# A change to a kernel

A Trainium2 kernel in Tile for eight cores. Each change is traced through the code before it is run; then its result is given, and at the end why.

## The inputs

From the reference program:

~~~python
D_MODEL = 1024
BATCH = 1
SEQ = 512
DEPTH = 2
HEAD_DIM = 64
BLOCK = 128
A_GROUPS = ((128, 1), (512, 4), (2048, 16))
A_HEADS = 8
A_TOTAL_HEADS = len(A_GROUPS) * A_HEADS
B_Q_HEADS = 8
B_KV_HEADS = 2
B_WINDOW = 128
C_HEADS = 8
C_Q_RANK = 256
C_KV_RANK = 128
C_NOPE = 64
C_ROPE = 32
C_V = 64
ROPE_BASE = 10000.0
REL_BUCKETS = 32
REL_MAX_DIST = 2048
N_REL_HEADS = A_TOTAL_HEADS + B_Q_HEADS
N_BRANCH = 3
BRANCH_WIDTH = 512
D_FF = 2816
CONV_WIDTH = 3
ALPHA = (2 * DEPTH) ** 0.25
BETA = (8 * DEPTH) ** -0.25
LN_EPS = 1e-5
RMS_EPS = 1e-6
NEG = -1e30
A_QKV_COLS = len(A_GROUPS) * 3 * A_HEADS * HEAD_DIM
B_Q_COLS = B_Q_HEADS * HEAD_DIM
B_KV_COLS = 2 * B_KV_HEADS * HEAD_DIM
C_DQ_COLS = C_Q_RANK
C_DKV_COLS = C_KV_RANK + C_ROPE
GATE_COLS = N_BRANCH * D_MODEL
D_IN = IN_SPLITS[-1] + GATE_COLS
kernel_name = "hybrid_dilated_swa_mla_convglu_block"
_drawn_inputs = setup_float32
def setup_float32(seed: int = 0) -> dict:
    key = jax.random.key(0)
    ks = jax.random.split(key, 20)
    f32 = jnp.float32
    nrm = lambda k, shape, scale: jax.random.normal(k, shape, f32) * scale
    return {
        'x': jax.random.normal(ks[0], (BATCH, SEQ, D_MODEL), f32),
        'rel_table': nrm(ks[1], (REL_BUCKETS, N_REL_HEADS), 0.2),
        'w_in': nrm(ks[2], (DEPTH, D_MODEL, D_IN), D_MODEL ** -0.5),
        'b_gate': nrm(ks[3], (DEPTH, GATE_COLS), 0.01),
        'sinks': nrm(ks[4], (DEPTH, B_Q_HEADS), 0.5),
        'q_norm_g': 1.0 + nrm(ks[5], (DEPTH, C_Q_RANK), 0.05),
        'kv_norm_g': 1.0 + nrm(ks[6], (DEPTH, C_KV_RANK), 0.05),
        'w_uq': nrm(ks[7], (DEPTH, C_Q_RANK, C_HEADS * (C_NOPE + C_ROPE)), C_Q_RANK ** -0.5),
        'w_ukv': nrm(ks[8], (DEPTH, C_KV_RANK, C_HEADS * (C_NOPE + C_V)), C_KV_RANK ** -0.5),
        'w_branch': nrm(ks[9], (DEPTH, N_BRANCH, BRANCH_WIDTH, D_MODEL), BRANCH_WIDTH ** -0.5 * BETA),
        'w_out': nrm(ks[10], (DEPTH, D_MODEL, D_MODEL), D_MODEL ** -0.5 * BETA),
        'ln1_g': 1.0 + nrm(ks[11], (DEPTH, D_MODEL), 0.05),
        'ln1_b': nrm(ks[12], (DEPTH, D_MODEL), 0.01),
        'w_ffn_up': nrm(ks[13], (DEPTH, D_MODEL, 2 * D_FF), D_MODEL ** -0.5),
        'conv_w': nrm(ks[14], (DEPTH, CONV_WIDTH, 2 * D_FF), CONV_WIDTH ** -0.5),
        'conv_b': nrm(ks[15], (DEPTH, 2 * D_FF), 0.01),
        'w_ffn_down': nrm(ks[16], (DEPTH, D_FF, D_MODEL), D_FF ** -0.5 * BETA),
        'ln2_g': 1.0 + nrm(ks[17], (DEPTH, D_MODEL), 0.05),
        'ln2_b': nrm(ks[18], (DEPTH, D_MODEL), 0.01),
    }
def setup_float32(seed=0):
    import zlib
    import numpy as np
    out = dict(_drawn_inputs(seed))
    spreads = {}
    factors = {'rel_table': 8.0,
     'b_gate': 8.0,
     'sinks': 8.0,
     'q_norm_g': 8.0,
     'kv_norm_g': 8.0,
     'w_uq': 2.96,
     'ln1_b': 3.887,
     'conv_b': 8.0,
     'ln2_b': 4.029}
    for name, (base, spread) in spreads.items():
        noise = np.random.default_rng([zlib.crc32(name.encode()), seed]).standard_normal(out[name].shape)
        drawn = base * np.exp(spread * noise) if base else spread * noise
        out[name] = __import__('jax').numpy.asarray(drawn.astype(out[name].dtype))
    for name, factor in factors.items():
        out[name] = (out[name] * factor).astype(out[name].dtype)
    return out
def setup_inputs():
    return {k: jnp.asarray(v).astype(jnp.bfloat16) for k, v in setup_float32(0).items()}
~~~

## The kernel

This version passes the check below. Parts that the changes do not touch are left out, as marked.

~~~python
import math
import ml_dtypes
import numpy as np
import concourse.bass as bass
from concourse import mybir
BF = mybir.dt.bfloat16
F32 = mybir.dt.float32
HF = mybir.dt.float16
A = mybir.AluOpType
AF = mybir.ActivationFunctionType
AX = mybir.AxisListType.X
G = [list(range(8))]
NEG = -1e30
ALPHA = 4.0 ** 0.25
# ... lines 15 to 25 left out
def _onehot():
    def block(n, valid, dist):
        d = np.arange(n) - 127
        oh = np.zeros((33, n), np.float32)
        ok = valid(d)
        b = _t5_bucket(np.maximum(dist(d), 0))
        for j in range(n):
            oh[b[j] if ok[j] else 32, j] = 1.0
        return oh
# ... lines 35 to 39 left out
def kernel(tc, ins, outs):
    nc = tc.nc
    bf = ml_dtypes.bfloat16
    pid = nc.partition_id()
    sync, vec, act, pool, pe = nc.sync, nc.vector, nc.scalar, nc.gpsimd, nc.tensor
# ... lines 45 to 55 left out
    cst_np = np.concatenate([ident_np, np.ones((128, 128), np.float32), perm_np.reshape(128, 512), causal_T, causal_Q,
                             np.full((128, 128), NEG, np.float32), 16.0 * ident_np], 1).astype(bf)
    cst_d = nc.inline_tensor(cst_np, name="cst_bf")
    oh_d = nc.inline_tensor(oh_np.astype(bf), name="cst_oh")
# ... lines 60 to 64 left out
    rope_k_d = nc.inline_tensor(rope_k, name="cst_rk")
    rope_q = np.concatenate([np.ones((64, 512), np.float32), np.concatenate([cos, cos], 1).T, np.concatenate([-sin, sin], 1).T], 0)
    rope_q_d = nc.inline_tensor(np.ascontiguousarray(rope_q), name="cst_rq")
    mask4_np = (p[:, None] % 4 == np.arange(4)[None, :]).astype(np.float32) / 16
    mask4_d = nc.inline_tensor(mask4_np, name="cst_m4")
    scratch = nc.dram_tensor("toep", [128, L], BF)
    with tc.sbuf_pool(name="cst", bufs=1) as cp, tc.sbuf_pool(name="wgt", bufs=1) as wp, \
            tc.sbuf_pool(name="sb", bufs=1) as sb, tc.psum_pool(name="ps", bufs=1) as pp:
        BUFS = {"a": 5, "o": 1, "g": 2}
        def psum(name, tag="a"):
            return pp.tile([128, 512], F32, name=name, tag=tag, bufs=BUFS[tag])
        def bcast(ap2, n):
            return ap2.unsqueeze(2).to_broadcast([ap2.shape[0], ap2.shape[1], n])
        def after(dma, ins):
            tc.add_manual_dep(dma.ins, ins.ins.name,
                              mybir.DependencyInfo(mybir.DependencyClass.Sync, mybir.DependencyReason.DATA), reason="load turn")
        def order(later, earlier):
            if later is not None and earlier is not None:
                tc.add_manual_dep(later.ins, earlier.ins.name,
                                  mybir.DependencyInfo(mybir.DependencyClass.NoSync, mybir.DependencyReason.DATA), reason="engine turn")
        cst = cp.tile([128, cst_np.shape[1]], BF, name="cst")
        sync.dma_start(out=cst[:, 0:256], in_=cst_d[:, 0:256])
        ident = cst[:, 0:128]
        ones = cst[:, 128:256]
        perm = cst[:, 256:768].rearrange("p (b i) -> p b i", b=4)
        cauT = cst[:, 768:896]
        cauQ = cst[:, 896:1024]
        negt = cst[:, 1024:1152]
        id16 = cst[:, 1152:1280]
        inv_n = cp.tile([128, 1], BF, name="inv_n")[:]
        vec.memset(inv_n, 1.0 / 1024.0)
        xnat = sb.tile([128, 4, 1024], BF, name="xnat", tag="ev")
# ... lines 97 to 106 stand in the diff
            for h in range(2):
                ld(out=t[:, 4 * h:4 * h + 4, :], in_=src[:, 4 * h:4 * h + 4, :])
            return t
        def load_in(l, js):
            src = ins["w_in"][l].rearrange("(k p) n -> p k n", p=128)
            a = lambda g, w: g * 1536 + w * 512 + pid * 64
            bq = 4608 + pid * 64
            bk = 5120 + (pid // 4) * 64
            bv = 5248 + (pid // 4) * 64
            wt = []
            cols = ((a(0, 0), a(1, 0)), (a(0, 1), a(1, 1)), (a(2, 0), bq), (a(2, 1), bk),
                                          (a(0, 2), bv), (a(1, 2), a(2, 2)))
            for j in js:
                c0, c1 = cols[j]
                t = wp.tile([128, 8, 128], BF, name=f"w_t{j}")
                ld(out=t[:, :, 0:64], in_=src[:, :, bass.ds(c0, 64)])
                ld(out=t[:, :, 64:128], in_=src[:, :, bass.ds(c1, 64)])
                wt.append(t)
            return wt
        def load_gate(l):
            src = ins["w_in"][l].rearrange("(k p) n -> p k n", p=128)
            wg = []
            for b in range(3):
                t = wp.tile([128, 8, 128], BF, name=f"w_g{b}")
                ld(out=t[:], in_=src[:, :, bass.ds(5792 + b * 1024 + pid * 128, 128)])
                wg.append(t)
            return wg
        def load_cu(l):
            wuq = wp.tile([128, 2, 128], BF, name="w_uq")
            ld(out=wuq[:, :, 0:96], in_=ins["w_uq"][l].rearrange("(k p) n -> p k n", p=128)[:, :, bass.ds(pid * 96, 96)])
            wukv = wp.tile([128, 128], BF, name="w_ukv")
            ld(out=wukv[:], in_=ins["w_ukv"][l][:, bass.ds(pid * 128, 128)])
            return wuq, wukv
        def load_br(l):
            wb = wp.tile([128, 3, 8, 128], BF, name="w_br")
            src = ins["w_branch"][l].rearrange("b (h d) n -> d b h n", d=64)
            for hf in range(2):
                for b in range(3):
                    ld(out=wb[64 * hf:64 * hf + 64, b, :, :], in_=src[:, b, :, bass.ds(pid * 128, 128)])
            wo = wp.tile([128, 8, 128], BF, name="w_o")
            ld(out=wo[:], in_=ins["w_out"][l].rearrange("(k p) n -> p k n", p=128)[:, :, bass.ds(pid * 128, 128)])
            return wb, wo
        def load_u(l):
            wu = wp.tile([128, 8, 704], BF, name="w_u")
            src = ins["w_ffn_up"][l].rearrange("(k p) n -> p k n", p=128)
            for h in range(2):
                ld(out=wu[:, :, 352 * h:352 * h + 352], in_=src[:, :, bass.ds(pid * 352 + 2816 * h, 352)])
            return wu
        def load_d(l):
            wd = wp.tile([128, 3, 1024], BF, name="w_d")
# ... lines 157 to 212 stand in the diff
            for tb in range(4):
                pe.matmul(ps[:, 128 * tb:128 * tb + 128], lhsT=xnat[:, tb, 128 * k:128 * k + 128], rhs=ident,
                          start=(tb == 0), stop=(tb == 3), skip_group_check=True)
            if k % 2:
                vec.tensor_copy(xT[:, k, :], ps[:])
            else:
                act.copy(xT[:, k, :], ps[:])
        xres = sb.tile([128, 512], F32, name="xres", tag="xres")
        pool.tensor_copy(xres[:], xT[:, bass.ds(pid, 1), :].rearrange("p o t -> p (o t)"))
        rtb = cp.tile([33, 4, 128], BF, name="rtb")
        vec.tensor_copy(rtb[:], rt[:].unsqueeze(2).to_broadcast([33, 4, 128]))
        tv = cp.tile([128, L], BF, name="tv")
        for g in range(4):
            o0, o1 = int(oh_off[g]), int(oh_off[g + 1])
            ps = psum("ps_tv", "g")
            pe.matmul(ps[:, 0:o1 - o0], lhsT=rtb[:, g, :], rhs=oh[:, o0:o1], start=True, stop=True)
# ... lines 229 to 232 left out
        for g in range(4):
            t = cp.tile([128, widths[g]], BF, name=f"bT{g}")
            src = bass.AP(scratch[:, :].tensor, int(oh_off[g]) + 127, [[L - 1, 128], [1, widths[g]]])
            pool.dma_start(out=t[:], in_=src)
            bT.append(t)
        pm = cp.tile([128, 70], F32, name="pm")
        pmc = cp.tile([128, 48], F32, name="pmc")
        pmh = cp.tile([128, 6], F32, name="pmh")
        pmch = cp.tile([128, 48], F32, name="pmch")
        pmb = cp.tile([128, 64], BF, name="pmb")
        vgb = cp.tile([128, 2, 16, 2], BF, name="vgb")
        dgc = {}
        gbo = cp.tile([128, 2, 2, 2], F32, name="gbo")
        def diag(eng, l, hf):
            if l not in dgc:
                dgc[l] = cp.tile([128, 2, 9, 128], HF, name="dgc")
            c0 = 12 * (2 * l + hf)
            return eng.tensor_tensor(dgc[l][:, hf, :, :], ident.unsqueeze(1).to_broadcast([128, 9, 128]),
                              bcast((pmch if hf else pmc)[:, c0:c0 + 9], 128), op=A.mult)
        def corr_rows(dst, l, which, parts, turn_):
            ps = psum("ps_cr", "g")
            off = 0
            for w, c0, c1 in parts:
                for k in range(8):
                    i_ = pe.matmul(ps[0:2, off:off + c1 - c0], lhsT=vgb[:, which, 8 * l + k, :], rhs=w[:, k, c0:c1],
                              start=(k == 0), stop=(k == 7), skip_group_check=True)
                    order(i_, turn_)
                off += c1 - c0
            act.copy(dst, ps[0:2, 0:off])
        def params_a():
            ps = psum("ps_pm", "g")
            pe.matmul(ps[:, 0:70], lhsT=prA[:], rhs=ident[0:70, 0:70], start=True, stop=True)
            vec.tensor_copy(pm[:], ps[:, 0:70])
            vec.tensor_scalar(pmh[:], ps[:, 64:70], 0.5, None, op0=A.mult)
            vec.tensor_copy(pmb[:], ps[:, 0:64])
            for l in range(2):
                for w_ in range(2):
                    for i in range(2):
                        pool.tensor_copy(gbo[:, l, w_, i:i + 1], pm[:, bass.ds(pid + 32 * w_ + 16 * i + 8 * l, 1)])
            vec.tensor_copy(vgb[:, :, :, 0], pmb[:].rearrange("p (w s k) -> p w s k", w=2, s=2)[:, :, 0, :])
            vec.tensor_copy(vgb[:, :, :, 1], pmb[:].rearrange("p (w s k) -> p w s k", w=2, s=2)[:, :, 1, :])
        def params_b(turn_):
            ps = psum("ps_pm", "g")
            i_ = pe.matmul(ps[:, 0:48], lhsT=prB[:], rhs=ident[0:48, 0:48], start=True, stop=True)
            order(i_, turn_)
            vec.tensor_copy(pmc[:], ps[:, 0:48])
            vec.tensor_scalar(pmch[:], ps[:, 0:48], 0.5, None, op0=A.mult)
        col = lambda i: pm[:, i:i + 1]
        bQ = []
        def build_bq():
            for g in range(4):
                wide = widths[g] == 256
                t = cp.tile([128, 512 if wide else 128], BF, name=f"bQ{g}")
                ps = psum("ps_bq", "g")
                pe.matmul(ps[:, 0:128], lhsT=bT[g][:, 0:128], rhs=ident, start=True, stop=True)
                if wide:
                    pe.matmul(ps[:, 128:256], lhsT=bT[g][:, 128:256], rhs=ident, start=True, stop=True)
# ... lines 290 to 295 left out
                bQ.append(t)
        v0b = cp.tile([128, 4, 2, 65], HF, name="v0b")
        v12 = cp.tile([128, 4, 2, 65], HF, name="v12")
        vC = cp.tile([128, 4, 65], HF, name="vC")
# ... lines 300 to 302 left out
        cn = cp.tile([64, 512], F32, name="cn")
        vec.memset(cn[:], 0.0)
        def stat_bc(m, j):
            return m[:, j:j + 1].to_broadcast([128, 128])
        def layer(l, X, W, nxt):
            if l:
                w_c, w_t, w_g = W["c"], W["t"], W["g"]
                wuq, wukv = W["cu"]
                xT, rB, rst, msr = X["y"], X["rB"], X["rst"], X["msr"]
                crow = W["crow"]
            else:
                w_c, w_t, w_g, (wuq, wukv), (wb, wo), (wu, wd) = W
                xT, xres = X[0], (X[1], sb.tile([128, 512], F32, name="xg"))
            ev_c = sb.tile([128, 8, 8, 64], HF, name="ev_c", tag="ev")
            oev = [sb.tile([128, 8, 256], HF, name=f"oev{b}") for b in range(3)]
            osend = [sb.tile([128, 256], HF, name=f"osend{b}") for b in range(3)]
            csend = sb.tile([128, 8, 64], HF, name="csend")
            order(pool.tensor_copy(wuq[:, :, 96:112], wuq[:, :, 80:96]), X["pw"] if l else None)
            order(pool.tensor_copy(wuq[:, :, 112:128], wuq[:, :, 64:80]), X["pw"] if l else None)
            with tc.collective(replica_groups=G, shared_outs=[ev_c[:]] + [o[:] for o in oev], sems=4, stream="att") as cc:
                s_c, s_o = cc.sems[0], cc.sems[1:]
                xo = sb.tile([128, 8, 64], HF, name="xo")
# ... lines 325 to 359 stand in the diff
                    rk = ropek
                    for k in range(8):
                        vec.tensor_copy(xo[:, k, :], xT[:, k, bass.ds(pid * 64, 64)])
                        pe.matmul(pc[0:64, 0:416], lhsT=xo[:, k, :], rhs=w_c[:, k, :], start=(k == 0), stop=(k == 7))
                ps = pc
                ss = sb.tile([64, 2], F32, name="c_ss")
                junk = sb.tile([64, 256], BF, name="c_junk")
# ... lines 367 to 369 left out
                if l:
                    vec.tensor_scalar(ss[:], ss[:], rc[:, 1:2], 1e-6, op0=A.mult, op1=A.add)
# ... lines 372 to 374 left out
                if l:
                    vec.tensor_scalar(rs[:], rs[:], rc[:, 0:1], None, op0=A.mult)
                vec.scalar_tensor_tensor(cn[:, 0:256], ps[0:64, 0:256], rs[:, 0:1], gqk[:, l, 0:256], op0=A.mult, op1=A.mult)
                vec.scalar_tensor_tensor(cn[:, 256:384], ps[0:64, 256:384], rs[:, 1:2], gqk[:, l, 256:384], op0=A.mult, op1=A.mult)
                kr = sb.tile([64, 2, 32], F32, name="c_kr")
                vec.tensor_tensor(kr[:, 0, :], ps[0:64, 384:416], rk[:, 0:32], op=A.mult)
                vec.tensor_tensor(kr[:, 1, 0:16], ps[0:64, 400:416], rk[:, 32:48], op=A.mult)
                vec.tensor_tensor(kr[:, 1, 16:32], ps[0:64, 384:400], rk[:, 48:64], op=A.mult)
# ... lines 383 to 387 left out
                ps = psum("ps_ct", "o")
                for j in range(8):
                    pe.matmul(ps[:, 64 * j:64 * j + 64], lhsT=chl[:, j // 4, 128 * (j % 4):128 * (j % 4) + 128], rhs=ident[0:64, 0:64],
# ... lines 391 to 396 left out
                for j in range(4):
                    if not l:
                        pst_[j] = psum("ps_t")
                        for k in range(8):
                            pe.matmul(pst_[j][:], lhsT=w_t[j][:, k, :], rhs=xT[:, k, :], start=(k == 0), stop=(k == 7))
                    ps = pst_[j]
                    t = sb.tile([128, 512], HF, name=f"qk{j}")
                    if l:
                        vec.scalar_tensor_tensor(t[:], ps[:], 1.0 if j % 2 else 0.125, rB[:], op0=A.mult, op1=A.mult)
# ... lines 406 to 409 left out
                    qk.append(t)
                q01, k01, q2b, k2b = qk
                xr = xT[:].rearrange("p k (i r) -> p k r i", r=4)
                ps = psum("ps_v", "g")
                for tb in range(4):
                    for k in range(8):
                        pe.matmul(ps[:, 128 * tb:128 * tb + 128], lhsT=xT[:, k, 128 * tb:128 * tb + 128], rhs=w_t[4][:, k, :],
                                  start=(k == 0), stop=(k == 7 and not l))
                    if l:
                        pe.matmul(ps[:, 128 * tb:128 * tb + 128], lhsT=msr[:, 128 * tb:128 * tb + 128], rhs=crow[:, 928:1056], start=False, stop=True)
                vps = ps[:].rearrange("p (t w d) -> p t w d", t=4, w=2)
                if l:
                    vec.tensor_tensor(v0b[:, :, :, 0:64], vps, rst[:].unsqueeze(2).unsqueeze(3).to_broadcast([128, 4, 2, 64]), op=A.mult)
                else:
                    vec.tensor_copy(v0b[:, :, :, 0:64], vps)
                ps = psum("ps_v", "g")
                for r in range(4):
                    for k in range(8):
# ... lines 428 to 434 stand in the diff
                    vec.tensor_tensor(v12[:, :, :, 0:64], vps, rm[:].unsqueeze(2).unsqueeze(3).to_broadcast([128, 4, 2, 64]), op=A.mult)
                else:
                    act.copy(v12[:, :, :, 0:64], vps)
                if not l:
# ... lines 439 to 444 stand in the diff
                        ps = psum(name)
                        bias = bq[:] if hb == 0 else bq[:, 256:512].unsqueeze(1).to_broadcast([128, 2, 256])
                        pe.matmul(ps[:], lhsT=ident, rhs=bias, start=True, stop=False, skip_group_check=True)
                        for u in range(2):
                            qb = 2 * hb + u
                            lt = q[lo:lo + 64, 128 * qb:128 * qb + 128]
                            if qb == 0:
# ... lines 452 to 455 left out
                        out.append(ps)
                    return out
                def s_dil(q, k, lo, bq, name):
                    ps = psum(name)
                    pe.matmul(ps[:], lhsT=ident, rhs=bq[:].unsqueeze(1).to_broadcast([128, 4, 128]), start=True, stop=False, skip_group_check=True)
# ... lines 461 to 474 left out
                vec.tensor_tensor(m0x[:], bcast(m0[:], 4), mask4[:].unsqueeze(1).to_broadcast([128, 4, 4]), op=A.mult)
                psm = psum("ps_m", "o")
# ... lines 477 to 480 left out
                vec.scalar_tensor_tensor(mA[:], psm[:, 0:4], 16.0, mA[:], op0=A.mult, op1=A.max)
                nA = sb.tile([128, 4], HF, name="nA")
                vec.tensor_scalar(nA[:], mA[:], -1.0 / 16, None, op0=A.mult)
# ... lines 484 to 487 left out
                vec.tensor_scalar(mBb[:], mB[:], sink[:, l:l + 1], -1.0 / 16, op0=A.max, op1=A.mult)
                esB = sb.tile([128, 4], F32, name="esB")
                act.activation(esB[:], mBb[:], AF.Exp, scale=16.0, bias=sink[:, l:l + 1])
                cT = lambda j: ev_c[:, j, :, :].rearrange("p r t -> p (r t)")
                psq = psum("ps_cq")
# ... lines 493 to 499 left out
                vec.tensor_tensor(rq[:], psq[:], ropeq[:], op=A.mult)
                act.copy(qC[:], rq[:])
                vec.tensor_tensor(qCl[:], rq[:], qC[:], op=A.subtract)
                ps = psum("ps_ck")
# ... lines 504 to 509 left out
                ps = psum("ps_cv")
# ... lines 511 to 515 left out
                for qbs in ((3,), (0, 2), (1,)):
                    ps = psum("ps_sc")
                    off = 0
                    for i, qb in enumerate(qbs):
                        n = 128 * (qb + 1)
                        sc_ = pe.matmul(ps[:, off:off + n], lhsT=qC[:, 128 * qb:128 * qb + 128], rhs=kC[:, 0:n], start=(i == 0), stop=False, skip_group_check=True)
                        pe.matmul(ps[:, off + n - 128:off + n], lhsT=ident, rhs=cauQ, start=False, stop=True, skip_group_check=True)
                        off += n
                    off = 0
                    for qb in qbs:
                        n = 128 * (qb + 1)
                        vec.tensor_reduce(mC[:, qb:qb + 1], ps[:, off:off + n], axis=AX, op=A.max)
                        off += n
                nC = sb.tile([128, 4], HF, name="nC")
                vec.tensor_scalar(nC[:], mC[:], -1.0 / 16, None, op0=A.mult)
# ... lines 531 to 579 left out
                for kbs in ((0,), (1, 3), (2,)):
                    ps = psum("ps_pc")
                    t = sb.tile([128, 512], HF, name=f"pC{kbs[0]}")
                    off = 0
# ... lines 584 to 631 left out
                def cor_u(hf, turn_):
                    corr_rows(crow_u[:, 352 * hf:352 * hf + 352], l, 0, [(wu, 352 * hf, 352 * hf + 352)], turn_)
                if not l:
                    order(pool.tensor_scalar(xres[1][:], xres[0][:], gbo[:, 0, 0, 0:1], 2.0 * ALPHA, op0=A.mult, op1=A.mult), kdone)
                else:
                    X["resid"](kdone)
                    xres = X["xr"], X["xg"]
                ps = psum("ps_o", "o")
# ... lines 640 to 652 left out
                ps = psum("ps_o", "o")
# ... lines 654 to 660 left out
                for b in range(3):
                    ps = psum("ps_g", "g")
                    for k in range(8):
                        i_ = pe.matmul(ps[:], lhsT=w_g[b][:, k, :], rhs=xT[:, k, :], start=(k == 0), stop=(k == 7 and not l))
                        order(i_, pB_ if b else None)
                        gate_ = i_
                    t = sb.tile([128, 512], HF, name=f"th{b}")
                    gsrc = ps
                    if l:
                        pe.matmul(ps[:], lhsT=crow[:, 1184 + 128 * b:1312 + 128 * b], rhs=msr[:], start=False, stop=True)
                        gsrc = t
                        vec.tensor_tensor(t[:], ps[:], rB[:], op=A.mult)
                    act.activation(t[:], gsrc[:], AF.Tanh, scale=0.5, bias=pmh[:, 3 * l + b:3 * l + b + 1])
                    th.append(t)
# ... lines 675 to 678 left out
            for n_, b in enumerate((2, 0, 1)):
                pss = [psum("ps_b") for _ in range(2)]
# ... lines 681 to 685 left out
                for h in range(2):
                    vec.scalar_tensor_tensor(t[:, 256 * h:256 * h + 256], th[b][:, 256 * h:256 * h + 256], 1.0, pss[h][:, 0:256], op0=A.add, op1=A.mult)
                if n_ == 1:
                    vec.tensor_tensor(t[:], t[:], pr_[0][:], op=A.add)
                pr_.append(t)
# ... lines 691 to 700 left out
            for hf in range(2):
                order(diag(vec, l, hf), msd_)
# ... lines 703 to 705 left out
            N1 = norm(l, 0, mix, xres, 2.0 * ALPHA, 4e-5)
# ... lines 707 to 712 left out
            y1, rB1, msr1 = N1["y"], N1["rB"], N1["msr"]
            def mains(j, h, turn_=None):
                m = ms_[j]
                ps = up[j, h] = psum("ps_u")
                first = None
                for hf in range(2):
                    c0 = 352 * hf + 128 * j
# ... lines 720 to 726 stand in the diff
                    pe.matmul(ps[0:m, 256 * hf:256 * hf + 256], lhsT=crow_u[:, c0:c0 + m], rhs=msr1[:, 256 * h:256 * h + 256],
                              start=False, stop=True, skip_group_check=True)
                vec.tensor_tensor(U[j][0:m, :, 2 + 256 * h:258 + 256 * h], ps[0:m, :].rearrange("p (a t) -> p a t", a=2),
                                  rB1[0:m, 256 * h:256 * h + 256].unsqueeze(1).to_broadcast([m, 2, 256]), op=A.mult)
                return first
            def conv_glu(j, h):
                m = ms_[j]
                ps = psum("ps_k", "g")
                for hf in range(2):
                    for tap in range(3):
                        c0 = 256 * h + tap
                        pe.matmul(ps[0:m, 256 * hf:256 * hf + 256], lhsT=dgc[l][0:m, hf, 2 * tap + j if j < 2 else 6 + tap, 0:m], rhs=U[j][0:m, hf, c0:c0 + 256],
                                  start=(hf == 0 and tap == 0), stop=(tap == 2), skip_group_check=True)
                bg, bv = 24 * l + 9 + j, 24 * l + 21 + j
                tg = sb.tile([128, 256], HF, name="tg", tag=f"tg{(j + h) % 2}")
                gg = sb.tile([128, 256], HF, name="gg", tag=f"gg{(j + h) % 2}")
                act.activation(tg[0:m, :], ps[0:m, 0:256], AF.Tanh, scale=0.5, bias=pmch[0:m, bg:bg + 1])
# ... lines 744 to 756 stand in the diff
                hd.append(conv_glu(j, h))
            pdone = N1["pw"]
            if l == 0:
                nxt(first_u)
            N1["resid"](pdone)
            dev = [sb.tile([128, 8, 256], HF, name=f"dev{h}", tag=f"md{h}") for h in range(2)]
            P = [sb.tile([128, 8, 256], HF, name=f"P{h}", tag=f"oev{h}") for h in range(2)]
            with tc.collective(replica_groups=G, shared_outs=[d[:] for d in dev], sems=2, stream="dwn") as cc:
                for h in range(2):
                    sl = slice(256 * h, 256 * h + 256)
                    for m in range(8):
                        ps = psum("ps_d")
# ... lines 769 to 776 left out
            def down(h, ps):
                if l == 0 and h == 1:
                    cr = W1["crow"] = wp.tile([2, 1568], HF, name="crow")
                    corr_rows(cr[:, 0:416], 0, 1, [(W1["c"], 0, 416)], lastd)
                    corr_rows(cr[:, 416:672], 0, 1, [(w, 0, 128) for w in W1["t"][0:2]], lastd)
                for k in range(8):
                    pe.matmul(ps[:, 0:256], lhsT=ident, rhs=dev[h][:, k, :], start=(k == 0), stop=(k == 7))
            N2 = norm(l, 1, down, (N1["xr"], N1["xg"]), ALPHA, 1e-5)
            return N2
        def norm(l, which, part, xres, alpha, eps):
            last = l == 1 and which == 1
            yev = sb.tile([128, 8, 512], HF, name=f"yev{which}", tag="xT" if which else "ev")
# ... lines 789 to 792 left out
            sq = sb.tile([128, 512], BF, name="sq")
            with tc.collective(replica_groups=G, shared_outs=[yev[:], stev[0][:], stev[1][:]], sems=4, stream=f"ln{which}") as cc:
                for h in range(2):
                    sl = slice(256 * h, 256 * h + 256)
                    ps = psum("ps_y")
                    part(h, ps)
                    vec.scalar_tensor_tensor(yg[:, sl], ps[:, 0:256], gbo[:, l, which, 0:1], xg[:, sl], op0=A.mult, op1=A.add)
                    vec.scalar_tensor_tensor(yb[:, sl], xres[:, sl], alpha, ps[:, 0:256], op0=A.mult, op1=A.add)
                    inc = cc.remote_dma_broadcast_einops(yev[:, :, sl], yg[:, sl], remote_sem=cc.sems[h], repeat="R p f -> S p R f")
                    cc.wait_inc(cc.sems[h], inc, acquire=[yev[:, :, sl]])
                    act.activation(sq[:, sl], yb[:, sl], AF.Square)
                    pst = psum("ps_st", "o")
# ... lines 805 to 807 left out
                    for u in range(2):
                        tb = 2 * h + u
                        st1 = pe.matmul(pst[:, 2 + u:3 + u], lhsT=sq[:, 128 * tb:128 * tb + 128], rhs=inv_n, start=False, stop=True, skip_group_check=True)
                    st = sb.tile([128, 4], F32, name=f"st{h}")
                    vec.tensor_copy(st[:], pst[:, 0:4])
                    inc = cc.remote_dma_broadcast_einops(stev[h][:], st[:], remote_sem=cc.sems[2 + h], repeat="R p f -> S p R f")
                    cc.wait_inc(cc.sems[2 + h], inc, acquire=[stev[h][:]])
            rB = sb.tile([128, 512], HF, name=f"rB{which}")
# ... lines 816 to 822 stand in the diff
                vec.tensor_reduce(tot[:], stev[h][:].rearrange("p r c -> p c r"), axis=AX, op=A.add)
                var = sb.tile([128, 2], F32, name=f"var{h}")
                vec.tensor_tensor(var[:], tot[:, 0:2], tot[:, 0:2], op=A.mult)
                vec.tensor_tensor(var[:], tot[:, 2:4], var[:], op=A.subtract)
                vec.tensor_scalar(var[:], var[:], 0.0, eps, op0=A.max, op1=A.add)
                msd = sb.tile([128, 2, 2], HF, name=f"msd{h}")
                vec.tensor_scalar(msd[:, :, 0], tot[:, 0:2], -1.0, None, op0=A.mult)
                rh = sb.tile([128, 2], HF, name=f"rh{h}")
                pw = pool.tensor_tensor(rh[:], var[:], nhalf[:, 0:2], op=A.pow)
                vec.tensor_tensor(msd[:, :, 1], var[:], rh[:], op=A.mult)
# ... lines 833 to 839 stand in the diff
                psb = psum("ps_bm", "g")
                for u in range(2):
                    bc[h] = pe.matmul(psb[:, 128 * u:128 * u + 128], lhsT=stat_bc(rh, u), rhs=ident, start=(u == 0), stop=True, skip_group_check=True)
                act.copy(rB[:, sl], psb[:, 0:256])
                for u in range(2):
# ... lines 845 to 851 stand in the diff
                tt = sb.tile([128, 512], F32, name="xrt", tag="rq")
                order(pool.tensor_tensor(tt[:], yb[:], nmuB[:], op=A.add), turn_)
                pool.tensor_tensor(tt[:], tt[:], rB[:], op=A.mult)
                pool.tensor_scalar(xr[:], tt[:], gb[:, 0:1], gb[:, 1:2], op0=A.mult, op1=A.add)
                xg_ = sb.tile([128, 512], F32, name="xg")
                gn, al = (gbo[:, 1, 0, 0:1], 2.0 * ALPHA) if which else (gbo[:, l, 1, 0:1], ALPHA)
                pool.tensor_scalar(xg_[:], xr[:], gn, al, op0=A.mult, op1=A.mult)
                N["xr"], N["xg"] = xr, xg_
            N["resid"] = resid
            return N
        W = (w_c, w_t, w_g, w_cu, w_br, w_ff)
        W1 = {}
        def load_mid(ins_):
            turn[0] = ins_
            W1["c"], W1["t"], W1["g"], W1["cu"], W1["u"] = load_c(1), load_in(1, range(6)), load_gate(1), load_cu(1), load_u(1)
# ... lines 867 to 869 left out
        N = layer(0, (xT, xres), W, load_mid)
        N = layer(1, N, W1, load_late)
        on = sb.tile([128, 4, 1024], BF, name="xout", tag="ev")
        for tb in range(4):
            for hf in range(2):
                ps = psum("ps_f")
                for k in range(4):
                    pe.matmul(ps[:, 128 * k:128 * k + 128], lhsT=N["y"][:, 4 * hf + k, 128 * tb:128 * tb + 128], rhs=ident,
                              start=(k == 0), stop=False, skip_group_check=True)
                pe.matmul(ps[:], lhsT=N["msr"][:, 128 * tb:128 * tb + 128], rhs=gbrow[:, 512 * hf:512 * hf + 512],
                          start=False, stop=True, skip_group_check=True)
                o_, r_ = on[:, tb, 512 * hf:512 * hf + 512], N["rst"][:, tb:tb + 1]
                if hf:
                    vec.tensor_scalar(o_, ps[:], r_, None, op0=A.mult)
# ... lines 884 to 886 left out
~~~

## The check

Each version is built for the chip and then run in the instruction-level simulator with its race detector on. The run must end, and the outputs must be finite and agree with the reference within bounds. A version can fail by a data race, a semaphore race, a deadlock, NaN or inf, wrong values, a read of memory that it has not written, or a refusal by the build. The simulator fills memory that was never written with NaN and refuses most reads of bytes that still belong to an earlier tile. Tile gives a tile its slot at its first write; tiles of one tag take their slots in the order in which the code first writes them, while other ready work may be reordered; a deadlock over slots is found when the kernel is built. The race detector takes semaphore waits and drains, with what follows from them, as order. Queue order serves between TensorE's matmuls and transposes, except in the row-tile case below; on another engine it does not order a compute instruction's write after an earlier compute instruction's read, whatever the distance. It also counts as data races, when nothing orders them, two engines on one PSUM bank and 32-partition quadrant, reads included; two matmuls from different row tiles of one tiling mode into one bank and quadrant; and two Pool instructions in which different Q7 cores both read or both write the same 16 partitions, the cores being counted from each operand's start partition. A wait on an engine's compute instruction covers its earlier compute instructions. Most reads of SBUF or PSUM bytes last written under another tensor's name are refused, padding included.

## Change 1, to the kernel above

~~~diff
--- before.py
+++ after.py
@@ -97,10 +97,18 @@
         for tb in range(4):
             sync.dma_start(out=xnat[:, tb, :], in_=ins["x"][0, 128 * tb:128 * tb + 128, :])
         turn = [None]
+        rate = [0]
         def ld(**kw):
             d = sync.dma_start(**kw)
             if turn[0] is not None:
                 after(d, turn[0])
+            weave(rate[0])
+        smalls = []
+        def small(**kw):
+            smalls.append(kw)
+        def weave(n):
+            for _ in range(min(n, len(smalls))):
+                sync.dma_start(**smalls.pop(0))
         def load_c(l):
             t = wp.tile([128, 8, 416], BF, name="w_c")
             src = ins["w_in"][l, :, 5376:5792].rearrange("(k p) n -> p k n", p=128)
@@ -157,56 +165,60 @@
             ld(out=wd[:, 0:2, :], in_=ins["w_ffn_down"][l][bass.ds(pid * 352, 256), :].rearrange("(k p) n -> p k n", p=128))
             ld(out=wd[0:96, 2, :], in_=ins["w_ffn_down"][l][bass.ds(pid * 352 + 256, 96), :])
             return wd
+        ropek = cp.tile([64, 64], F32, name="ropek")
+        small(out=ropek[:], in_=rope_k_d[bass.ds(pid * 64, 64), :])
+        gqk = cp.tile([64, 2, 384], BF, name="gqk")
+        for l in range(2):
+            small(out=gqk[:, l, 0:256], in_=ins["q_norm_g"][l].unsqueeze(0).to_broadcast([64, 256]))
+            small(out=gqk[:, l, 256:384], in_=ins["kv_norm_g"][l].unsqueeze(0).to_broadcast([64, 128]))
         rt = cp.tile([33, 4], BF, name="rt")
         vec.memset(rt[32:33, :], NEG)
         for g in range(4):
-            act.dma_start(out=rt[0:32, g:g + 1], in_=ins["rel_table"][:, bass.ds(g * 8 + pid, 1)])
+            small(out=rt[0:32, g:g + 1], in_=ins["rel_table"][:, bass.ds(g * 8 + pid, 1)])
         oh = cp.tile([33, L], BF, name="oh")
-        act.dma_start(out=oh[:], in_=oh_d[:, :])
-        ropek = cp.tile([64, 64], F32, name="ropek")
-        act.dma_start(out=ropek[:], in_=rope_k_d[bass.ds(pid * 64, 64), :])
-        gqk = cp.tile([64, 2, 384], BF, name="gqk")
-        for l in range(2):
-            act.dma_start(out=gqk[:, l, 0:256], in_=ins["q_norm_g"][l].unsqueeze(0).to_broadcast([64, 256]))
-            act.dma_start(out=gqk[:, l, 256:384], in_=ins["kv_norm_g"][l].unsqueeze(0).to_broadcast([64, 128]))
-        w_c = load_c(0)
-        act.dma_start(out=cst[:, 256:1280], in_=cst_d[:, 256:1280])
-        w_t = load_in(0, range(6))
-        w_cu = load_cu(0)
+        small(out=oh[:], in_=oh_d[:, :])
+        small(out=cst[:, 256:1280], in_=cst_d[:, 256:1280])
         mask4 = cp.tile([128, 4], F32, name="mask4")
-        act.dma_start(out=mask4[:], in_=mask4_d[:, :])
+        small(out=mask4[:], in_=mask4_d[:, :])
         ropeq = cp.tile([128, 512], F32, name="ropeq")
-        act.dma_start(out=ropeq[:], in_=rope_q_d[:, :])
+        small(out=ropeq[:], in_=rope_q_d[:, :])
         sk_b = cp.tile([128, 2], BF, name="sk_b")
-        act.dma_start(out=sk_b[:], in_=ins["sinks"][:, bass.ds(pid, 1)].rearrange("l o -> (l o)").unsqueeze(0).to_broadcast([128, 2]))
+        small(out=sk_b[:], in_=ins["sinks"][:, bass.ds(pid, 1)].rearrange("l o -> (l o)").unsqueeze(0).to_broadcast([128, 2]))
         sink = cp.tile([128, 2], F32, name="sink")
-        vec.tensor_copy(sink[:], sk_b[:])
         nhalf = cp.tile([128, 4], F32, name="nhalf")
         vec.memset(nhalf[:], -0.5)
         prA = cp.tile([70, 128], BF, name="prA")
         prB = cp.tile([48, 128], BF, name="prB")
         pool.memset(prB[:], 0.0)
-        w_g = load_gate(0)
         for l in range(2):
-            act.dma_start(out=prA[64 + 3 * l:67 + 3 * l, :],
+            small(out=prA[64 + 3 * l:67 + 3 * l, :],
                            in_=ins["b_gate"][l].rearrange("(b c) -> b c", b=3)[:, bass.ds(pid * 128, 128)])
         for i, k in enumerate(("ln1_g", "ln1_b", "ln2_g", "ln2_b")):
-            act.dma_start(out=prA[16 * i:16 * i + 16, :], in_=ins[k].rearrange("l (k p) -> (l k) p", p=128))
+            small(out=prA[16 * i:16 * i + 16, :], in_=ins[k].rearrange("l (k p) -> (l k) p", p=128))
         for l in range(2):
             for h in range(2):
                 off = pid * 352 + 2816 * h
                 r0 = 12 * (2 * l + h)
                 cw = ins["conv_w"][l]
-                act.dma_start(out=prB[r0:r0 + 6, :], in_=cw[:, bass.ds(off, 256)].rearrange("a (t p) -> a t p", t=2))
-                act.dma_start(out=prB[r0 + 6:r0 + 9, 0:96], in_=cw[:, bass.ds(off + 256, 96)])
+                small(out=prB[r0:r0 + 6, :], in_=cw[:, bass.ds(off, 256)].rearrange("a (t p) -> a t p", t=2))
+                small(out=prB[r0 + 6:r0 + 9, 0:96], in_=cw[:, bass.ds(off + 256, 96)])
                 cb = ins["conv_b"][l, bass.ds(off, 352)]
-                act.dma_start(out=prB[r0 + 9:r0 + 11, :], in_=cb[0:256].rearrange("(t p) -> t p", p=128))
-                act.dma_start(out=prB[r0 + 11:r0 + 12, 0:96], in_=cb[256:352].unsqueeze(0))
+                small(out=prB[r0 + 9:r0 + 11, :], in_=cb[0:256].rearrange("(t p) -> t p", p=128))
+                small(out=prB[r0 + 11:r0 + 12, 0:96], in_=cb[256:352].unsqueeze(0))
         gbrow = cp.tile([2, 1024], BF, name="gbrow")
-        act.dma_start(out=gbrow[0:1, :], in_=ins["ln2_g"][1].unsqueeze(0))
-        act.dma_start(out=gbrow[1:2, :], in_=ins["ln2_b"][1].unsqueeze(0))
+        small(out=gbrow[0:1, :], in_=ins["ln2_g"][1].unsqueeze(0))
+        small(out=gbrow[1:2, :], in_=ins["ln2_b"][1].unsqueeze(0))
+        w_c = load_c(0)
+        rate[0] = 1
+        w_t = load_in(0, range(6))
+        rate[0] = 2
+        w_cu = load_cu(0)
+        w_g = load_gate(0)
+        rate[0] = 4
         w_br = load_br(0)
         w_ff = (load_u(0), load_d(0))
+        weave(len(smalls))
+        vec.tensor_copy(sink[:], sk_b[:])
         xT = sb.tile([128, 8, 512], HF, name="xT", tag="xT")
         for k in range(8):
             ps = psum("ps_x")
@@ -325,35 +337,43 @@
                 pc = psum("ps_c", "a" if l else "o")
                 pst_ = [psum("ps_t") for _ in range(4)] if l else [None] * 4
                 if l:
-                    for h in range(2):
-                        if h:
-                            vec.tensor_copy(xo[:], xT[:, :, bass.ds(pid * 64, 64)])
-                            own = sb.tile([2, 64], HF, name="own")
-                            vec.tensor_copy(own[:], msr[:, bass.ds(pid * 64, 64)])
-                            rown = sb.tile([1, 64], HF, name="rown")
-                            vec.tensor_copy(rown[:], rB[0:1, bass.ds(pid * 64, 64)])
-                            for k in range(8):
-                                pe.matmul(pc[0:64, 0:416], lhsT=xo[:, k, :], rhs=w_c[:, k, :], start=(k == 0), stop=False, skip_group_check=True)
-                            c_ = pe.matmul(pc[0:64, 0:416], lhsT=own[:], rhs=crow[:, 0:416], start=False, stop=True, skip_group_check=True)
-                            corr_rows(crow[:, 672:1184], 0, 1, [(w, 0, 128) for w in W["t"][2:6]], c_)
-                            corr_rows(crow[:, 1184:1568], 0, 1, [(w, 0, 128) for w in W["g"]], c_)
-                            prm = psum("ps_rm", "g")
-                            for r in range(4):
-                                pe.matmul(prm[:, r:r + 1], lhsT=rB[0:1, :].rearrange("p (i r) -> p r i", r=4)[:, r, :], rhs=ones[0:1, 0:1],
-                                          start=(r == 0), stop=True, skip_group_check=True)
-                            pe.matmul(prm[0:64, 4:5], lhsT=rown[:], rhs=ones[0:1, 0:1], start=False, stop=True, skip_group_check=True)
-                            rm = sb.tile([128, 4], F32, name="rm")
-                            rc = sb.tile([64, 2], F32, name="rc")
-                            vec.tensor_copy(rc[:, 0:1], prm[0:64, 4:5])
-                            vec.tensor_copy(rm[:], prm[:, 0:4])
-                            vec.tensor_tensor(rc[:, 1:2], rc[:, 0:1], rc[:, 0:1], op=A.mult)
-                            rk = sb.tile([64, 64], F32, name="rk")
-                            vec.tensor_scalar(rk[:], ropek[:], rc[:, 0:1], None, op0=A.mult)
-                        for j in range(4):
-                            for k in range(8):
-                                i_ = pe.matmul(pst_[j][:, 256 * h:256 * h + 256], lhsT=w_t[j][:, k, :], rhs=xT[:, k, 256 * h:256 * h + 256],
-                                          start=(k == 0 and h == 0), stop=False, skip_group_check=True)
-                                order(i_, c_ if h else None)
+                    def t_half(j, h, turn_=None):
+                        for k in range(8):
+                            i_ = pe.matmul(pst_[j][:, 256 * h:256 * h + 256], lhsT=w_t[j][:, k, :], rhs=xT[:, k, 256 * h:256 * h + 256],
+                                           start=(k == 0 and h == 0), stop=False, skip_group_check=True)
+                            order(i_, turn_)
+                        return i_
+                    t_half(0, 0)
+                    t_half(1, 0)
+                    t_half(2, 0, X["rw"][0])
+                    th0_ = t_half(3, 0, X["rw"][0])
+                    vec.tensor_copy(xo[:], xT[:, :, bass.ds(pid * 64, 64)])
+                    for k in range(8):
+                        i_ = pe.matmul(pc[0:64, 0:416], lhsT=xo[:, k, :], rhs=w_c[:, k, :], start=(k == 0), stop=False, skip_group_check=True)
+                        order(i_, th0_)
+                    order(X["rw"][1], i_)
+                    t1_ = t_half(0, 1, X["rw"][1])
+                    own = sb.tile([2, 64], HF, name="own")
+                    vec.tensor_copy(own[:], msr[:, bass.ds(pid * 64, 64)])
+                    rown = sb.tile([1, 64], HF, name="rown")
+                    vec.tensor_copy(rown[:], rB[0:1, bass.ds(pid * 64, 64)])
+                    c_ = pe.matmul(pc[0:64, 0:416], lhsT=own[:], rhs=crow[:, 0:416], start=False, stop=True, skip_group_check=True)
+                    order(c_, t1_)
+                    prm = psum("ps_rm", "g")
+                    for r in range(4):
+                        pe.matmul(prm[:, r:r + 1], lhsT=rB[0:1, :].rearrange("p (i r) -> p r i", r=4)[:, r, :], rhs=ones[0:1, 0:1],
+                                  start=(r == 0), stop=True, skip_group_check=True)
+                    rm_ = pe.matmul(prm[0:64, 4:5], lhsT=rown[:], rhs=ones[0:1, 0:1], start=False, stop=True, skip_group_check=True)
+                    rm = sb.tile([128, 4], F32, name="rm")
+                    rc = sb.tile([64, 2], F32, name="rc")
+                    vec.tensor_copy(rc[:, 0:1], prm[0:64, 4:5])
+                    vec.tensor_copy(rm[:], prm[:, 0:4])
+                    vec.tensor_tensor(rc[:, 1:2], rc[:, 0:1], rc[:, 0:1], op=A.mult)
+                    rk = sb.tile([64, 64], F32, name="rk")
+                    vec.tensor_scalar(rk[:], ropek[:], rc[:, 0:1], None, op0=A.mult)
+                    for j in range(1, 4):
+                        t3_ = t_half(j, 1, rm_)
+                    corr_rows(crow[:, 672:1184], 0, 1, [(w, 0, 128) for w in W["t"][2:6]], t3_)
                     for j in range(4):
                         pe.matmul(pst_[j][:], lhsT=crow[:, 416 + 128 * j:544 + 128 * j], rhs=msr[:], start=False, stop=True, skip_group_check=True)
                 else:
@@ -428,7 +448,7 @@
                         pe.matmul(ps[:, 128 * r:128 * r + 128], lhsT=xr[:, k, r, :], rhs=w_t[5][:, k, :],
                                   start=(k == 0), stop=(k == 7 and not l))
                     if l:
-                        pe.matmul(ps[:, 128 * r:128 * r + 128], lhsT=msr[:].rearrange("p (i r) -> p r i", r=4)[:, r, :], rhs=crow[:, 1056:1184],
+                        v_ = pe.matmul(ps[:, 128 * r:128 * r + 128], lhsT=msr[:].rearrange("p (i r) -> p r i", r=4)[:, r, :], rhs=crow[:, 1056:1184],
                                   start=False, stop=True)
                 vps = ps[:].rearrange("p (t w d) -> p t w d", t=4, w=2)
                 if l:
@@ -439,6 +459,8 @@
                     build_bq()
                     params_a()
                 mod4 = lambda t, lo: t[lo:lo + 64, :].rearrange("p (i r) -> p r i", r=4)
+                if l:
+                    corr_rows(crow[:, 1184:1568], 0, 1, [(w, 0, 128) for w in W["g"]], v_)
                 def s_band(q, k, lo, bq, name):
                     out = []
                     for hb in range(2):
@@ -720,7 +742,7 @@
                     for k in range(8):
                         i_ = pe.matmul(ps[0:m, 256 * hf:256 * hf + 256], lhsT=wu[:, k, c0:c0 + m], rhs=y1[:, k, 256 * h:256 * h + 256],
                                        start=(hf == 0 and k == 0), stop=False, skip_group_check=True)
-                        order(i_, turn_)
+                        order(i_, turn_ if hf or h else None)
                         first = first or i_
                 for hf in range(2):
                     c0 = 352 * hf + 128 * j
@@ -744,13 +766,13 @@
                 act.activation(gg[0:m, :], ps[0:m, 0:256], AF.Identity, bias=pmc[0:m, bg:bg + 1])
                 vec.scalar_tensor_tensor(gg[0:m, :], tg[0:m, :], 1.0, gg[0:m, :], op0=A.add, op1=A.mult)
                 return vec.scalar_tensor_tensor(hT[j][0:m, 256 * h:256 * h + 256], ps[0:m, 256:512], pmch[0:m, bv:bv + 1], gg[0:m, :], op0=A.add, op1=A.mult)
-            bc0, bc1 = N1["bc"]
+            bc0, bc1 = N1["rw"]
             mains(0, 0)
-            mains(1, 0)
-            first_u = mains(2, 0, bc0)
-            mains(0, 1)
+            mains(1, 0, bc0)
+            first_u = mains(2, 0)
+            mains(0, 1, bc1)
             hd = [conv_glu(0, 0)]
-            mains(1, 1, bc1)
+            mains(1, 1)
             hd.append(conv_glu(1, 0))
             mains(2, 1)
             for j, h in ((2, 0), (0, 1), (1, 1), (2, 1)):
@@ -816,7 +838,7 @@
             nmuB = sb.tile([128, 512], HF, name="nmuB")
             rst = sb.tile([128, 4], F32, name=f"rst{which}")
             msr = sb.tile([2, 512], HF, name=f"msr{which}")
-            bc = [None, None]
+            bc, rw = [None, None], [None, None]
             for h in range(2):
                 sl = slice(256 * h, 256 * h + 256)
                 tot = sb.tile([128, 4], F32, name=f"tot{h}")
@@ -833,7 +855,7 @@
                 vec.tensor_copy(rst[:, 2 * h:2 * h + 2], rh[:])
                 psr = psum("ps_row", "o")
                 for u in range(2):
-                    pe.matmul(psr[0:2, 128 * u:128 * u + 128], lhsT=msd[:, u, :], rhs=ident, start=(u == 0), stop=True, skip_group_check=True)
+                    rw[h] = pe.matmul(psr[0:2, 128 * u:128 * u + 128], lhsT=msd[:, u, :], rhs=ident, start=(u == 0), stop=True, skip_group_check=True)
                 vec.tensor_copy(msr[:, sl], psr[0:2, 0:256])
                 if last:
                     continue
@@ -845,7 +867,7 @@
                     pe.matmul(psb[:, 256 + 128 * u:384 + 128 * u], lhsT=msd[:, u, 0:1].to_broadcast([128, 128]), rhs=ident,
                               start=False, stop=True, skip_group_check=True)
                 act.copy(nmuB[:, sl], psb[:, 256:512])
-            N = dict(y=yev, rB=rB, rst=rst, msr=msr, bc=bc, pw=pw, st1=st1)
+            N = dict(y=yev, rB=rB, rst=rst, msr=msr, bc=bc, rw=rw, pw=pw, st1=st1)
             def resid(turn_):
                 gb = gbo[:, l, which, :]
                 xr = sb.tile([128, 512], F32, name="xr", tag="xres" if which else "x1r")
~~~

### Trace

1. The hunks in diff order.
- Loads: `ld` gains `weave(rate[0])`. `small` queues keyword sets and `weave(n)` issues up to n of them on `sync`.
- Constants: every `act.dma_start` there becomes `small`. The weight loads move below them, `weave(len(smalls))` flushes the list, and the `sink` copy moves after the flush.
- Layer 1 start: `t_half` replaces the `h` loop. It touches `pst_` (tag a), `pc` (tag a), `prm` (tag g), `xo`, `own`, `rown` and `crow`. It adds order edges, one of them on `X["rw"][1]`.
- Second `ps_v`: its matmul is named `v_`.
- `corr_rows(crow[:, 1184:1568], ...)` moves below `params_a`.
- `mains`: the turn applies only `if hf or h`.
- `mains` calls: the turns become `N1["rw"]`, at (1,0) and (0,1).
- `norm`: `rw[h]` records the `psr` matmul and is returned in `N`.

2. The deferred loads: does any read come before its queued write in program order? Queued buffers are `ropek`, `gqk`, `rt`, `oh`, `cst[:, 256:1280]`, `mask4`, `ropeq`, `sk_b`, `prA`, `prB` and `gbrow`. During `load_c(0)` the rate is 0, so nothing is issued. `load_in` has 6 × 2 = 12 calls at rate 1, so 12 smalls go out. `load_cu` (2 calls) and `load_gate` (3 calls) at rate 2 issue 10 more, and the later loads issue up to 4 per call. `weave(len(smalls))` empties whatever is left. The first readers include the `sink` copy, placed just after the flush, then `rtb` reading `rt`, `ps_tv` reading `oh`, and `params_a` reading `prA`. All stand below. The `xT` transposes use `ident`, which is `cst[:, 0:128]` and comes from the earlier direct load of columns 0:256. `act` no longer issues these loads, and every consumer sits on a tracked tile, so Tile supplies the waits.

3. Could a queued set capture a wrong loop value, or `weave` be missing when it is called? The keyword arguments are evaluated at the `small(...)` call, so `l`, `h`, `r0` and `off` are fixed then. `weave` is defined before the first `ld` call. `vec.memset(rt[32:33, :], NEG)` and `pool.memset(prB[:], 0.0)` are traced before the queued writes, so the data rows overwrite the zeros and not the reverse. In `load_mid` the rate is 4 but the list is empty, so `min(n, 0)` issues nothing. None of these DMAs casts or transposes: `prA`, `prB`, `gqk`, `sk_b` and `cst` are BF from BF inputs, and `ropek`, `ropeq` and `mask4` are F32 from constants written as float32 where shown (`rope_k` itself is in left-out lines). The Trainium skill's DMA page names SP as well as ACT as HWDGE issuers, so the queue is legal for them.

4. `order(X["rw"][1], i_)` makes an instruction traced in layer 0's second norm wait for one traced later. Can that form a cycle? `rw[1]` is the u=1 matmul into the h=1 `psr`. `i_` is the k=7 matmul into `pc`, with `t_half`'s own `i_` being local. Going backward from `i_`: it needs `w_c`, `xo`, `th0_` and a slot for `pc`. `xo` is a VectorE copy of `xT`, which needs both halves of `yev`; those come from the broadcast and its `cc.wait_inc` inside the collective, before `rw`. `th0_` waits for `X["rw"][0]`, the h=0 matmul, which needs `msd` of h=0 and not the h=1 row. `w_c` of layer 1 was loaded behind `first_u`. None of these reaches `rw[1]`.

5. Can a slot close the cycle instead? Tag a has 5 slots. The first writes in order are `pst_[0]`, `pst_[1]`, `pst_[2]`, `pst_[3]`, `pc`: exactly five, after the two `ps_y` tiles. Each `ps_y` is freed by the `yg` and `yb` operations, which precede the statistics. Tag o has one slot; the h=1 `psr` takes it at its u=0 matmul and keeps it until `msr` is copied. Layer 1's `pc` uses "a" (`"a" if l else "o"`), and the next tag-o tile is `ps_ct`, later still. Nothing between needs tag o. Tag g has two slots: the h=1 `psb` needs `rh` and `msd`, not `rw[1]`, and precedes `prm`.

6. Could VectorE's queue block, with the `msr` copy standing ahead of the `xo` copy? The `msr` copy depends on `rw[1]`, which depends on `i_`, which depends on the `xo` copy. A scheduler that follows dependencies must therefore place the `xo` copy first. The chain after it is `i_`, `rw[1]`, `msr`, `own`, `c_`, and also `rw[1]`, `t1_`, `c_`. It runs one way.

7. Accumulation in `pst_`: does the h=1 half clear or miss the h=0 half? `start=(k == 0 and h == 0)` clears the bank's bits once. The h=1 columns 256:512 are then clear and the first write overwrites, as the Trainium skill's PSUM page describes for later groups on disjoint columns. For j=0 the h=1 matmuls follow `rw[1]`, hence `th0_`. For j=1..3 they follow `rm_`. Same-bank TensorE writes keep queue order under Tile. `pc` opens with `start` at k=0 in its own bank and `c_` adds the last term.

8. `crow` columns: who writes each before its read? Columns 0:672 are written in `down`. `c_` reads 0:416. `corr_rows(crow[:, 672:1184], ...)` now follows `t3_` but is traced before the `pst_` corrections, which read 416:928, and before the `ps_v` reads of 928:1056 and 1056:1184. Columns 1184:1568 are written after `v_`, and the gates read `1184 + 128 * b` later, at most to 1568. Each `ps_cr` uses at most 512 columns. In tag g the order becomes `prm`, `ps_cr`, `ps_v`, `ps_v`, `ps_cr`; every one is read out by VectorE or ScalarE without needing a later one.

9. `prm` still has `start` only at r=0, and its column 4 finds clear bits and overwrites. `rc` reads 0:64 of column 4 and `rm` reads columns 0:4; both follow by tracked dependency. `rm` is still written before `v12` uses it, and `rk` before `kr` reads it.

10. `mains` in both layers: (1,0) holds its hf=1 matmuls behind `rw[0]`, and (0,1) holds all of its matmuls behind `rw[1]`. Here `rw` is traced earlier and needs no `ps_u`. Tag a takes six `ps_u` tiles in five slots; the sixth waits for VectorE's h=0 write of `U[0]`, which needs `rB1` and `msr1` of h=0 only. `first_u` has lost its turn but is still a real matmul for the loads' Sync edge. For layer 0's N1, `rw` is filled on both trips.

11. Weighing: no cycle, unwritten byte or unordered access was found. The riskiest addition is the backward edge `order(X["rw"][1], i_)`. It is closed by `pc` taking tag a and by `xo` reading only `yev`, neither of which needs the h=1 row. The forecast is that the version passes, with remaining doubt over how the builder treats an edge to a later instruction.

Verdict before the run: it passes the check (chance of passing: 77 in 100).

### Result

The version passed the check.

## Why change 1 passed

A near version read memory that it had not written, or went out of bounds:

~~~text
concourse.bass_interp.WorkerFailure: Worker process crashed during simulation: 1 (exit code 1), 2 (exit code 1), 3 (exit code 1), 4 (exit code 1), 6 (exit code 1), 8 (exit code 1)
Worker 1 raised RuntimeError: Attempt to read data for sbuf tensor sk_b_129 (id: 15) accessed memory that's uninitialized
(The other workers' errors are in this exception's `raised`, and on stderr.)
~~~

From that version to this one:

~~~diff
--- before.py
+++ after.py
@@ -186,5 +186,4 @@
         small(out=sk_b[:], in_=ins["sinks"][:, bass.ds(pid, 1)].rearrange("l o -> (l o)").unsqueeze(0).to_broadcast([128, 2]))
         sink = cp.tile([128, 2], F32, name="sink")
-        vec.tensor_copy(sink[:], sk_b[:])
         nhalf = cp.tile([128, 4], F32, name="nhalf")
         vec.memset(nhalf[:], -0.5)
@@ -220,4 +219,5 @@
         w_ff = (load_u(0), load_d(0))
         weave(len(smalls))
+        vec.tensor_copy(sink[:], sk_b[:])
         xT = sb.tile([128, 8, 512], HF, name="xT", tag="xT")
         for k in range(8):
~~~

The easiest place to break is the queue itself. `small(...)` only appends keyword arguments; the DMA into `sk_b` exists once `weave` runs `sync.dma_start(**smalls.pop(0))`. Tile derives order from accesses as the code issues them, so a reader issued before the pop has no write to wait for. The message fits that rule, and the passing version differs from the failing one only in where the reader is issued.

The near version kept `vec.tensor_copy(sink[:], sk_b[:])` right after `small(out=sk_b[:], ...)`. The list was still unpopped there, and the run stopped with "sbuf tensor sk_b_129 (id: 15) accessed memory that's uninitialized". The message does not name the instruction, but that copy is the only printed read of `sk_b` and the only line that differs between the two versions.

This version moves the copy below `weave(len(smalls))`. Counting the queue, `sk_b` is the 14th of 38 entries: `load_in` issues 12 and the first `ld` in `load_cu(0)` issues the 13th and 14th. The final flush covers anything left, so the copy has a tracked producer. The first printed readers of `rt`, `oh` and `prA` also stand below the flush.

The other risk, `order(X["rw"][1], i_)`, closes no cycle: `i_` needs `xo`, `w_c` and `th0_`, none of which needs the h=1 row matmul.

On a chip. No chip run of this version is shown, and a pass in the simulator leaves that open.

The trace in hindsight. The forecast was right. Step 2 decided it: it found the `sink` copy "placed just after the flush", the very line whose earlier place made the near version fail. Its counts recount correctly: 12 entries from `load_in`, then 10 from `load_cu` and `load_gate`, which leaves 16 of 38 for the later loads. Steps 4 to 6 rightly closed the backward edge. Step 3 relied on the left-out definition of `rope_k` for its dtype and said so. The result settles step 11's doubt about an edge to a later instruction: the build accepted it and the simulation ended.

To carry over. When DMA starts are put in a list to be issued later, check that every reader of each destination is issued after the pop of its entry, because Tile orders a read only behind a write already issued.
